# A change to a kernel

A Trainium2 kernel in raw Bass. Each change is traced through the code before it is run; then its result is given, and at the end why.

## The inputs

From the reference program:

~~~python
D_MODEL = 1024
BATCH = 1
SEQ = 128
DEPTH = 2
DEC_BATCH = 1
DEC_SEQ = 512
PAST_LEN = 128
GRID_W = 64
HEAD_DIM = 64
AXIS_DIM = HEAD_DIM // 2
GQA_HEADS = 8
GQA_KV_HEADS = 2
DIFF_HEADS = 4
FOURIER_GROUPS = 4
FOURIER_GROUP_DIM = 128
FOURIER_WIDTH = FOURIER_GROUPS * FOURIER_GROUP_DIM
GQA_WIDTH = GQA_HEADS * HEAD_DIM
GQA_KV_WIDTH = GQA_KV_HEADS * HEAD_DIM
DIFF_QK_WIDTH = DIFF_HEADS * 2 * HEAD_DIM
DIFF_V_WIDTH = DIFF_HEADS * 2 * HEAD_DIM
N_BRANCHES = 3
IN_WIDTH = (FOURIER_WIDTH + GQA_WIDTH + 2 * GQA_KV_WIDTH + 2 * DIFF_QK_WIDTH
            + DIFF_V_WIDTH + N_BRANCHES * D_MODEL)
N_EXPERTS = 16
N_EXPERT_GROUPS = 4
EXPERTS_PER_GROUP = N_EXPERTS // N_EXPERT_GROUPS
TOP_K = 2
D_EXPERT = 256
ROPE_THETA = 10000.0
Q_BLOCK = 128
EPS = 1e-6
kernel_name = 'hybrid_fourier_gqa_diffattn_moe_prefix_dit_step'
F32 = jnp.float32
~~~

## The kernel

This version passes the check below. Parts that the changes do not touch are left out, as marked.

~~~python
from contextlib import ExitStack
import numpy as np
import concourse.bass as bass
from concourse import mybir
F32 = mybir.dt.float32
F32R = mybir.dt.float32r
ALU = mybir.AluOpType
ACT = mybir.ActivationFunctionType
AX = mybir.AxisListType
P = 128
D = 1024
KD = D // P
DEPTH = 2
N_PROMPT, N_SAMPLE, N_PAST = 128, 512, 128
TOK = N_PROMPT + N_SAMPLE
TT = TOK // P
HALF = TOK // 2
# ... lines 18 to 20 left out
FG, FGD = 4, 128
BW = 512
IN_COLS = 2816
WC = 256
NE, NG, EPG = 16, 4, 4
DE = 256
EPS = 1e-6
NH = 3
CH_QG, CH_KVG, CH_QD, CH_KD, CH_VD, CH_GATE = 2, 4, 5, 7, 9, 11
N_WIN = CH_GATE
N_STREAM = N_WIN + 12 + 4
SCALE = HD ** -0.5
# ... lines 33 to 37 left out
GROUP = 10
PAD = 2 * GROUP - 2
def build(nc, a, debug=None):
    names = set()
    with ExitStack() as ctx:
        ctx.enter_context(nc.allow_non_contiguous_dma(reason="small strided loads"))
        base = (nc.sbuf_base + 63) // 64 * 64
        def at(name, shape, off, dt=F32):
            assert name not in names and off % 32 == 0
            names.add(name)
            return nc.alloc_sbuf_tensor_at(name, shape, dt, offset=base + off)
        K = 1024
        x_T = at("x_T", [P, KD, TOK], 0)
        h_hi = at("h_hi", [P, KD, TOK], 20 * K, F32R)
        h_lo = at("h_lo", [P, KD, TOK], 40 * K, F32R)
        o = 60 * K
        ident = at("ident", [P, P], o)
        ones = at("ones", [P, P], o + 512)
        cond_T = at("cond_T", [P, KD, 2], o + 1024)
        mod_T = [at(f"mod_T{i}", [P, 48, 2], off) for i, off in enumerate((o + 1088, o + 3072))]
        gain_T = at("gain_T", [P, 16], o + 1472)
        mul1 = at("mul1", [P, KD, 2], o + 1536)
# ... lines 60 to 68 left out
        eps = at("eps", [P, 1], o + 1664)
# ... lines 70 to 72 left out
        Z = o + 3840
        Z = (Z + 63) // 64 * 64
        LIMIT = nc.sbuf_usable_end - base
        psum = ctx.enter_context(nc.psum_tensor("psum", [P, 8, 512], F32))
        def pair(n):
            return psum[:, 2 * (n % 4):2 * (n % 4) + 2, :]
# ... lines 79 to 81 left out
        def sem(name):
            s = ctx.enter_context(nc.semaphore(name))
            sems.append(s)
            return s
# ... lines 86 to 90 left out
        n_t, n_h, n_hi, n_lo = (sem(x) for x in ("norm_scaled", "norm_h", "norm_hi", "norm_lo"))
# ... lines 92 to 114 left out
        def modulate_act(act, h, mul, shift, kc):
            act.wait_ge(n_t, kc + 1)
            for s, (c0, c1) in enumerate(((0, N_PROMPT), (N_PROMPT, TOK))):
                act.activation(h[:, kc % NH, c0:c1], h[:, kc % NH, c0:c1], ACT.Identity,
                               bias=shift[:, kc, s:s + 1], scale=mul[:, kc, s:s + 1]).then_inc(n_h, 1)
        def modulate_dve(dve, h, rstd):
            for kc in range(KD + 1):
                if kc < KD:
                    if kc >= NH:
                        dve.wait_ge(n_lo, kc - NH + 1)
                    dve.tensor_tensor(h[:, kc % NH, :], x_T[:, kc, :], rstd[:, :], ALU.mult).then_inc(n_t, 1)
                if kc >= 1:
                    dve.wait_ge(n_h, 2 * kc)
                    dve.tensor_copy(h_hi[:, kc - 1, :], h[:, (kc - 1) % NH, :]).then_inc(n_hi, 1)
# ... lines 129 to 132 left out
        def mm_split(pe, out, st_hi, st_lo, mv_hi, mv_lo, start, stop):
            for n, (st, mv) in enumerate(((st_hi, mv_hi), (st_hi, mv_lo), (st_lo, mv_hi))):
                for q, dst in enumerate(out):
                    mm = pe.matmul(dst, st, mv[q], start=start and n == 0, stop=stop and n == 2)
            return mm
        def add_gated(dve, f, src, gate, done):
            parts = ((0, 0, 0, P), (1, 0, P, HALF), (1, 1, 0, HALF))
# ... lines 140 to 209 left out
        m_0, m_c, m_mm, m_ev, m_tr, m_cp, m_done, m_l, m_sg, s_row, s_lay = (sem(x) for x in (
            "cond_pad_cleared", "cond_pad_ready", "mod_product", "mod_evacuated", "mod_turned", "mod_kept", "mod_done", "lambda_step",
            "subln_gain", "gain_rows_loaded", "layer_small_loaded"))
        M = Z
        raw = [at(f"raw{i}", [P, KD, WC], M + 8 * K * i) for i in range(2)]
        whi = [at(f"whi{i}", [P, KD, WC], M + 16 * K + 8 * K * i, F32R) for i in range(2)]
        wlo = [at(f"wlo{i}", [P, KD, WC], M + 32 * K + 8 * K * i, F32R) for i in range(2)]
# ... lines 217 to 223 left out
        R = M + 63 * K
        assert R + 25 * K <= LIMIT, (R + 25 * K, LIMIT)
        u_T = at("u_T", [P, FG, TOK], M + 10 * K)
# ... lines 227 to 233 left out
        var_mix = at("var_mix", [P, TOK], R + 5 * K)
        rstd_mix = at("rstd_mix", [P, TOK], R + 7680)
        h_mix = at("h_mix", [P, NH, TOK], R)
# ... lines 237 to 268 left out
        s_full, s_free = sem("psum_full"), sem("psum_free")
# ... lines 270 to 341 left out
        before = at("before", [P, P], Z + 143 * K + 256)
# ... lines 343 to 378 left out
        assert 2560 + 320 * 17 + 2560 <= 10592 and 11008 + 4 * P <= 12 * K and Z + 144 * K <= LIMIT
        y_ab = [at(f"y_ab{t}", [P, 2, D], (20 + 8 * t) * K if t < 4 else Z + 104 * K) for t in range(TT)]
        sq_e = [at(f"sq_e{i}", [P, KD, P], Z + (112 + 4 * i) * K) for i in range(2)]
        nx_ld = [sem(f"w_in_next_loaded{i}") for i in range(2)]
        nx_hi, nx_lo = sem("w_in_next_hi"), sem("w_in_next_lo")
# ... lines 384 to 389 stand in the diff
        f_t, f_sc, f_e, f_last, f_g, f_s = (sem(x) for x in (
            "out_turned", "out_scaled", "out_gained", "out_last", "out_gain_loaded", "out_stored"))
        def keep_turned(act, f):
            act.wait_ge(k_t, f + 1)
            act.activation(h_tok[:, :, :].rearrange("p t (l c h) -> p t l c h", l=KD, c=KD)[:, :, :, f, :],
# ... lines 395 to 401 stand in the diff
        x_lo = {r: sem(f"expert_{r}_lo") for r in "gu"}
        h_ld = [sem(f"h_sel_loaded{i}") for i in range(2)]
        y_st = [sem(f"y_sel_stored{i}") for i in range(2)]
        y_ld = [sem(f"y_rows_loaded{i}") for i in range(TT)]
        r_c, r_x, r_q, r_lg, r_lk, r_lt, r_sd, r_sg, r_st, r_rk = (sem(x) for x in (
            "route_consts_loaded", "x_gained_ready", "x_squared", "route_sums", "route_sums_kept", "route_sums_turned",
            "norm2_std", "router_scores", "routing_step", "ranks_ready"))
        c_sw, c_pe, c_dg, c_sh, c_kp = (sem(x) for x in (
            "shift_router_step", "shift_logits_ready", "shift_diag_ready", "shift_row_ready", "shift_row_kept"))
        k_t, k_a, k_d, k_s, k_pk = (sem(x) for x in ("x_gained_turned", "x_gained_kept", "h_tok_ready", "h_rows_written",
                                                     "first_rows_marked"))
        x_th, x_hh, x_hl, x_gu, x_sg, x_gt, x_ac, x_ta, x_ak, x_dn, x_y0, x_y1 = (sem(x) for x in (
            "h_sel_turned", "h_T_hi", "h_T_lo", "gate_up_ready", "gate_sigmoid_x", "gate_gated", "act_ready", "act_turned",
            "act_T_kept", "down_ready", "y_sel_first_half", "y_sel_second_half"))
        m_za, m_zb, m_zt = (sem(x) for x in ("y_a_scaled", "y_summed", "y_turned"))
        x_step = sem("moe_residual")
# ... lines 418 to 431 left out
        for layer in range(DEPTH):
            first, last = layer == 0, layer == DEPTH - 1
# ... lines 434 to 437 left out
            shift1, gate1 = mods[:, 0:8, :], mods[:, 16:24, :]
            shift2, gate2 = mods[:, 24:32, :], mods[:, 40:48, :]
            with nc.Block() as block:
                @block.sync
                def _(sp):
# ... lines 443 to 446 left out
                    def stream(i):
# ... lines 448 to 451 left out
                        elif i < N_WIN + 12:
                            m, b = divmod(i - N_WIN, 3)
                            c0 = IN_COLS + b * D + m * WC
# ... lines 455 to 478 left out
                    sp.dma_start(k_cache[:, 2:6, :], a["cache_diff_k"][0, layer].rearrange("n h m d -> n h (m d)")).then_inc(s_kc, 16)
                    sp.dma_start(v_tok[:, 0, 0:P], a["cache_gqa_v"][0, layer].rearrange("n h d -> n (h d)")).then_inc(s_cv, 16)
                    sp.dma_start(v_tok[:, 0, P:640], a["cache_diff_v"][0, layer].rearrange("n h d -> n (h d)")).then_inc(s_cv, 16)
# ... lines 482 to 484 left out
                    sp.dma_start(a["new_gqa_k"][0, layer].rearrange("n h d -> n (h d)"), k_out_g[:, :]).then_inc(s_store, 16)
                    sp.wait_ge(s_free, unit_no[("z", CH_VD + 1, 0)] + 1)
                    sp.dma_start(a["new_diff_k"][0, layer].rearrange("n h m d -> n (h m d)"), k_out_d[:, :]).then_inc(s_store, 16)
                    sp.dma_start(a["new_gqa_v"][0, layer].rearrange("n h d -> n (h d)"), v_tok[:, 5, 0:P]).then_inc(s_store, 16)
                    sp.dma_start(a["new_diff_v"][0, layer].rearrange("n h d -> n (h d)"), v_tok[:, 5, P:640]).then_inc(s_store, 16)
                    def load_rest(k):
# ... lines 491 to 495 left out
                        else:
                            sp.wait_ge(s_full, unit_no[("z", N_WIN - 1, TT - 1)] + 1)
                        l, c0 = rest_columns(k)
# ... lines 499 to 505 left out
                    for n in range(12):
                        m, b = divmod(n, 3)
                        if n == 0:
                            sp.wait_ge(t_pv, NA)
                            sp.wait_ge(t_o, NA)
                            if first:
# ... lines 512 to 515 left out
                        if n == 0 and first:
# ... lines 517 to 521 left out
                    if first:
                        sp.wait_ge(s_rows0, 16)
                @block.gpsimd
                def _(pool):
                    if first:
                        pool.memset(wr[:, KD * NE:(KD + 1) * NE], 0.0)
                        pool.memset(eps[:, :], EPS)
                        pool.memset(cond_pad[:, :, :], 0.0).then_inc(m_0, 1)
                    def lo(i):
                        pool.wait_ge(w_hi, i + 1 - ahead)
                        pool.tensor_tensor(wlo[i % 2][:, :, :], raw[i % 2][:, :, :], whi[i % 2][:, :, :].bitcast(F32),
                                           ALU.subtract).then_inc(w_lo, 1)
# ... lines 534 to 540 stand in the diff
                    for m in range(4):
                        for b in range(3):
                            if N_WIN + 3 * m + b + 2 < N_STREAM:
                                lo(N_WIN + 3 * m + b + 2)
                        for fc in range(2):
                            pool.wait_ge(g_hi, 2 * m + fc + 1)
                            pool.tensor_tensor(mg_lo[:, 2 * m + fc, :], mg[:, fc, :], mg_hi[:, 2 * m + fc, :].bitcast(F32),
                                               ALU.subtract).then_inc(g_lo, 1)
# ... lines 549 to 551 left out
                def _(act):
                    def hi(i):
                        act.wait_ge(w_ld[i % 2], 16 * (i // 2 + 1 - ahead // 2))
                        act.activation(whi[i % 2][:, :, :], raw[i % 2][:, :, :], ACT.Copy).then_inc(w_hi, 1)
                    if first:
# ... lines 557 to 562 left out
                    def small_loads():
                        act.dma_start(qk_gain[:, 0, :], a["gqa_q_norm"][layer].partition_broadcast(P)).then_inc(s_lay, 16)
                        act.dma_start(qk_gain[:, 1, :], a["gqa_k_norm"][layer].partition_broadcast(P)).then_inc(s_lay, 16)
                        act.dma_start(sub_raw[:, :], a["diff_subln_g"][layer].rearrange("(p a) -> p a", a=1)).then_inc(s_lay, 16)
                        act.dma_start(lam_c[:, :], a["c_lambda"][layer].partition_broadcast(P)).then_inc(s_lay, 16)
                        act.dma_start(lam_in[:, :, :, :].rearrange("p a b d -> p (a b) d"),
                                      a["diff_lambda"][layer].partition_broadcast(P)).then_inc(s_lay, 16)
                    if first:
                        small_loads()
                    if first:
# ... lines 573 to 576 left out
                        root(act, n1, var_mix)
                        hi(0)
                        hi(1)
                        for j in range(MC):
                            act.wait_ge(m_mm, j + 1)
                            if j >= 2:
# ... lines 583 to 597 stand in the diff
                            act.activation(ab[:, u[1] % 2, :], flat(n)[:, 0:6 * P], ACT.Copy).then_inc(s_free, 1)
                            if u[1] in (1, 2):
                                hi(u[1] + 1)
                        elif u[0] == "y":
                            act.activation(y_T[:, u[1], 0:P], pair(n)[:, 0, 0:P], ACT.Copy)
                            act.activation(y_T[:, u[1], P:TOK], pair(n)[:, 1, :], ACT.Copy).then_inc(s_free, 1)
                        elif u[0] == "kcache":
                            act.activation(k_T[:, :, 0:P], flat(n)[:, 0:6 * P].rearrange("p (c k) -> p c k", c=6),
                                           ACT.Copy).then_inc(s_free, 1)
                        elif u[0] == "z":
# ... lines 608 to 612 left out
                            if c == CH_KVG:
                                act.activation(v_tok[:, key_tile(t), 0:P], flat(n)[:, P:2 * P], ACT.Copy)
                                act.activation(z_s[:, i % 4, 0:P], flat(n)[:, 0:P], ACT.Copy).then_inc(s_free, 1)
                            elif c >= CH_VD:
                                c0 = P + (c - CH_VD) * WC
                                act.activation(v_tok[:, key_tile(t), c0:c0 + WC], flat(n)[:, 0:WC], ACT.Copy).then_inc(s_free, 1)
                            else:
                                if c in (CH_KD, CH_KD + 1) and t == 0:
                                    c0 = (c - CH_KD) * WC
                                    act.activation(k_out_d[:, c0:c0 + WC], flat(n)[:, 0:WC], ACT.Copy)
                                act.activation(z_s[:, i % 4, :], flat(n)[:, 0:WC], ACT.Copy).then_inc(s_free, 1)
                            if c < CH_QD:
# ... lines 625 to 627 left out
                                act.wait_ge(s_free, n + 1)
                                act.activation(z_q[:, 0:w], z_s[:, i % 4, 0:w], ACT.Square).then_inc(s_vs, 1)
                                act.wait_ge(s_vs, 3 * n_sqrt + 3)
                                act.activation(z_d[:, 0:w // HD], z_v[:, 0:w // HD], ACT.Sqrt).then_inc(s_va, 1)
# ... lines 632 to 634 left out
                        else:
# ... lines 636 to 638 left out
                            if c in (CH_QG, CH_QG + 1, CH_QD, CH_QD + 1):
                                q0 = 2 * (c - CH_QG) if c < CH_QD else 4 + 2 * (c - CH_QD)
                                act.activation(q_T[:, q0:q0 + 2, t * P:(t + 1) * P], src, ACT.Copy,
                                               scale=SCALE).then_inc(s_free, 1)
                            else:
                                k0 = 0 if c == CH_KVG else 2 + 2 * (c - CH_KD)
                                act.activation(k_T[:, k0:k0 + 2, kt * P:(kt + 1) * P], src, ACT.Copy).then_inc(s_free, 1)
# ... lines 646 to 656 left out
                    def keep_T(i):
                        n, w = (2 if att[i][0] == "g" else 1), keys_of(i)
                        act.wait_ge(t_tr, i + 1)
                        if i == 0:
                            act.wait_ge(w_lo, N_WIN + (1 if first else 2) - ahead)
                        if i >= 2:
                            act.wait_ge(t_pv, i - 1)
                        act.activation(prob_T[i % 2][:, 0:n, :, :].rearrange("p m t q -> p m (t q)")[:, :, 0:w],
                                       turned_probs[:, 0:n, 0:w], ACT.Copy).then_inc(t_pt, 1)
# ... lines 666 to 678 left out
                    act.activation(od_r[:, :], od_ss[:, :], ACT.Sqrt).then_inc(d_2, 1)
                    if first:
                        hi(N_WIN + 1)
                    for m in range(4):
                        for b in range(3):
                            for fc in range(2):
# ... lines 685 to 688 left out
                                act.activation(sig_m[:, g % 2, :].rearrange("p (a b) -> p a b", a=2),
                                               pair(g % 2)[:, :, 0:HALF], ACT.Sigmoid).then_inc(g_sig, 1)
                            if (m, b) == (0, 0):
                                for h in range(DH):
                                    act.wait_ge(d_t, h + 1)
                                    act.wait_ge(m_sg, 1)
                                    act.activation(q_T[:, 4 + h, :], flat(h % 2)[:, 0:TOK], ACT.Copy,
                                                   scale=sub_gain[:, 0:1]).then_inc(d_k, 1)
                            if first and (m, b) == (0, 2):
                                act.dma_start(h_rows.rearrange("(t p) d -> p t d", p=P),
                                              a["c_zero"].unsqueeze(1).to_broadcast([P, N_TILES, D])).then_inc(s_rows0, 16)
                            if N_WIN + 3 * m + b + 2 < N_STREAM:
                                hi(N_WIN + 3 * m + b + 2)
                        for fc in range(2):
                            act.wait_ge(g_acc, 4 * (m + 1))
                            act.activation(mg_hi[:, 2 * m + fc, :], mg[:, fc, :], ACT.Copy).then_inc(g_hi, 1)
# ... lines 705 to 709 left out
                    for f in range(KD):
                        act.wait_ge(o_add, f + 1)
                        act.activation(xm[:, f, 0:P], x_T[:, f, 0:P], ACT.Copy, scale=mul2[:, f, 0:1])
                        act.activation(xm[:, f, P:TOK], x_T[:, f, P:TOK], ACT.Copy, scale=mul2[:, f, 1:2]).then_inc(r_x, 1)
                        if f % 2 == 1 and N_WIN + 14 + f // 2 < N_STREAM:
                            hi(N_WIN + 14 + f // 2)
                        if 1 <= f <= 4:
                            s, hf = divmod(f - 1, 2)
                            act.wait_ge(c_sh, f)
                            act.activation(shift_row[:, s, :].rearrange("p (l m) -> p l m", l=KD)[:, :, hf * 64:(hf + 1) * 64],
                                           psum[:, 7, :].rearrange("p (m l) -> p l m", l=KD), ACT.Copy).then_inc(c_kp, 1)
                    act.activation(junk[:, 0:1], eps[:, :], ACT.Sqrt)
                @block.vector
                def _(dve):
                    def scaled_gain(mul, col, g0):
                        return dve.scalar_tensor_tensor(
                            out=mul[:, :, :], in0=mods[:, col:col + 8, :], scalar=1.0,
                            in1=gain_T[:, g0:g0 + 8].unsqueeze(2).to_broadcast([P, KD, 2]), op0=ALU.add, op1=ALU.mult)
                    if first:
# ... lines 729 to 731 left out
                        rstd_of(dve, n1, var_mix, rstd_mix)
                        dve.wait_ge(m_tr, 1)
                        dve.tensor_copy(gain_T[:, :], psum[:, 4, 0:16]).then_inc(m_cp, 1)
                        dve.tensor_copy(gain_1[:, :], psum[:, 4, 64:80])
                        dve.tensor_copy(bias_T[:, :, :], psum[:, 4, 0:P].rearrange("p (l c) -> p l c", l=DEPTH)[:, :, 16:64]).then_inc(m_cp, 1)
                        dve.wait_ge(m_cp, 2)
                        dve.wait_ge(m_tr, MC)
# ... lines 739 to 748 stand in the diff
                    dve.tensor_reduce(lam_s[:, :], lam_pr[:, :, :], AX.X, ALU.add).then_inc(m_l, 1)
                    dve.tensor_scalar(sub_gain[:, :], sub_raw[:, :], lam_c[:, 1:2], None, ALU.mult).then_inc(m_sg, 1)
                    dve.wait_ge(m_l, 3)
                    dve.tensor_tensor(lam_d[:, :], lam_e[:, 1:2], lam_e[:, 0:1], ALU.subtract).then_inc(m_l, 1)
                    dve.wait_ge(m_l, 4)
                    dve.tensor_tensor(neg_lam[:, :], lam_d[:, :], lam_c[:, 0:1], ALU.subtract).then_inc(m_l, 1)
# ... lines 755 to 758 left out
                    for g in range(FG):
                        dve.wait_ge(s_free, unit_no[("u", g)] + 1)
                        u_s = u_T[:, g, P:TOK]
                        dve.tensor_tensor(fold[:, 0, g, 1:2 * P], u_s[:, 1:2 * P], u_s[:, 4 * P - 1:2 * P:-1], ALU.add)
                        dve.tensor_tensor(fold[:, 1, g, 1:2 * P], u_s[:, 1:2 * P], u_s[:, 4 * P - 1:2 * P:-1], ALU.subtract)
# ... lines 764 to 772 left out
                    for i, (c, t) in enumerate(turned):
# ... lines 774 to 778 left out
                        dve.wait_ge(s_free, zn + 1)
                        if i >= 1:
                            dve.wait_ge(s_rope, i)
                        if i >= 4:
                            dve.wait_ge(s_full, unit_no[("x",) + turned[i - 4]] + 1)
                        if is_gqa(c):
                            dve.wait_ge(s_vs, 3 * n_sqrt + 1)
                            dve.tensor_reduce(z_ss[:, 0:nh], z_q[:, 0:w].rearrange("p (h d) -> p h d", d=HD),
                                              AX.X, ALU.add).then_inc(s_vs, 1)
                            dve.wait_ge(s_vs, 3 * n_sqrt + 2)
                            dve.tensor_scalar(z_v[:, 0:nh], z_ss[:, 0:nh], 1.0 / HD, EPS, ALU.mult, ALU.add).then_inc(s_vs, 1)
# ... lines 790 to 820 left out
                        else:
                            dve.tensor_tensor(outs[0], outs[0], tv, ALU.add).then_inc(s_rope, 1)
# ... lines 823 to 844 left out
                    def keep_mods(k0):
                        src = psum[:, 7, 256:256 + 4 * GROUP].rearrange("p (q u s) -> p u q s", q=2, s=2)
                        for u0, u1 in group_parts(k0):
                            l, c0 = rest_columns(k0 + u0)
                            c1 = c0 // P + 2 * (u1 - u0)
# ... lines 850 to 879 left out
                    if first:
                        dve.wait_ge(m2_cp, 1)
                        dve.tensor_copy(gain_T[:, :], gain_1[:, :]).then_inc(m2_cp, 1)
# ... lines 883 to 885 left out
                    dve.tensor_scalar(od_ss[:, :], od_ss[:, :], 1.0 / (2 * HD), EPS, ALU.mult, ALU.add).then_inc(d_1, 1)
                    dve.wait_ge(d_2, 1)
                    dve.reciprocal(od_ss[:, :], od_r[:, :]).then_inc(d_1, 1)
# ... lines 889 to 894 left out
                    for m in range(4):
                        for b in range(3):
                            for fc in range(2):
# ... lines 898 to 911 left out
                                if b > 0:
                                    dve.wait_ge(g_pfree, g + 1)
                                    dve.tensor_tensor(mg[:, fc, :], mg[:, fc, :], mg_t[:, :], ALU.add).then_inc(g_acc, 1)
# ... lines 915 to 921 left out
                    dve.tensor_reduce(swr[:, :, :], sw[:, :, :, :], AX.X, ALU.add).then_inc(c_sw, 1)
                    for f in range(KD):
# ... lines 924 to 928 left out
                        dve.tensor_tensor(sq2[:, f % 2, :], x_T[:, f, :], x_T[:, f, :], ALU.mult).then_inc(r_q, 1)
                        if f == 0:
                            dve.memset(top2[:, TT * NE:(TT + 1) * NE], 0.0)
                        if f == KD - 2:
                            dve.wait_ge(c_pe, 1)
                            dve.tensor_copy(crow[:, 0, :], psum[:, 7, 0:NE])
                            dve.tensor_copy(crow[:, 1:TT, :], psum[:, 7, NE:2 * NE].unsqueeze(1).to_broadcast([P, TT - 1, NE])).then_inc(c_sw, 1)
                @block.tensor
                def _(pe):
# ... lines 938 to 944 left out
                    if first:
# ... lines 946 to 949 left out
                        pe.transpose(psum[:, 4, 0:P], row_in[:, :], ident[:, :])
                        pe.wait_ge(m_c, 1)
                        for j in range(MC):
# ... lines 953 to 955 left out
                            for kc in range(KD):
                                q = kc % 4
                                mm = pe.matmul(psum[32 * q:32 * q + 32, j % 2, :], cond_pad[:, kc, PAD:PAD + 32], wm[j][:, kc, :],
                                               start=(kc < 4), stop=(kc >= 4))
                            mm.then_inc(m_mm, 1)
# ... lines 961 to 967 stand in the diff
                                pe.wait_ge(waits, kc + 1)
                            cs = slice(fc * P, (fc + 1) * P)
                            mm = mm_split(pe, [dst[:, 0, 0:HALF], dst[:, 1, 0:HALF]],
                                          whi[i % 2][:, kc, cs], wlo[i % 2][:, kc, cs],
                                          [mv_hi[:, kc, 0:HALF], mv_hi[:, kc, HALF:TOK]],
                                          [mv_lo[:, kc, 0:HALF], mv_lo[:, kc, HALF:TOK]], kc == 0, kc == KD - 1)
# ... lines 974 to 980 stand in the diff
                            mm = mm_split(pe, [pair(g)[:, 0, 0:HALF], pair(g)[:, 1, 0:HALF]],
                                          whi[g // 2][:, kc, cs], wlo[g // 2][:, kc, cs],
                                          [h_hi[:, kc, 0:HALF], h_hi[:, kc, HALF:TOK]],
# ... lines 984 to 989 stand in the diff
                        if u[0] == "u":
                            continue
                        elif u[0] == "ab":
                            g = u[1]
                            if g == 0:
                                pe.wait_ge(s_small, 16 * 4)
                            pe.wait_ge(s_fd, g + 2)
                            pe.matmul(flat(n)[:, 0:2 * P], u_T[:, g, 0:P], dft_ch[:, :], start=True, stop=True)
# ... lines 998 to 1003 left out
                            pe.matmul(flat(n)[:, 4 * P:5 * P], u_mid[:, g, :], dft_ch[:, 0:P],
                                      start=False, stop=True).then_inc(s_full, 1)
                        elif u[0] == "y":
                            g = u[1]
                            pe.wait_ge(s_free, unit_no[("ab", g)] + 1)
                            for part in range(2):
                                pe.matmul(pair(n)[:, 0, 0:P], ab[:, g % 2, part * P:(part + 1) * P], dft_pr[:, part, :],
                                          start=(part == 0), stop=(part == 1))
                            for part in range(2):
                                for j in range(2):
                                    k = 2 + 2 * part + j
                                    mm = pe.matmul(pair(n)[:, 1, :], ab[:, g % 2, k * P:(k + 1) * P], dft_tab[:, part, j, :],
                                                   start=(k == 2), stop=(k == 5))
                            mm.then_inc(s_full, 1)
                        elif u[0] == "kcache":
# ... lines 1019 to 1021 left out
                            mm.then_inc(s_full, 1)
                        elif u[0] == "z":
# ... lines 1024 to 1029 left out
                            mm.then_inc(s_full, 1)
                        else:
# ... lines 1032 to 1036 left out
                            mm.then_inc(s_full, 1)
# ... lines 1038 to 1058 left out
                    def turn_rest():
                        for q in range(2):
                            c0 = 256 + 2 * GROUP * q
# ... lines 1062 to 1140 left out
                    def route_sums(f):
                        pe.wait_ge(r_x, f + 1)
                        pe.wait_ge(r_q, f + 1)
                        for q in range(4):
                            c0, w = ((0, 3 * P), (3 * P, 2 * P))[q // 2]
# ... lines 1146 to 1271 left out
                def _(act):
                    def hi(i, r):
# ... lines 1274 to 1277 left out
                        act.activation(gu_hi[i % 2][:, n, :, :], gu_raw[i % 2][:, n, :, :], ACT.Copy).then_inc(x_hi[r], 1)
                    def h_high(i):
# ... lines 1280 to 1282 left out
                        act.activation(hT_hi[i % 2][:, :, :].rearrange("p k s -> p (k s)"), flat(1)[:, :],
                                       ACT.Copy).then_inc(x_hh, 1)
# ... lines 1285 to 1289 left out
                    def keep_y(i):
# ... lines 1291 to 1293 left out
                        act.activation(y_sel[i % 2][:, 0:512], psum[:, 5, :], ACT.Copy).then_inc(x_y0, 1)
                    def keep_act(i):
# ... lines 1296 to 1298 left out
                        act.activation(aT[i % 2][:, :, :].rearrange("p j s -> p (j s)"), psum[:, 4, 0:2 * P],
                                       ACT.Copy).then_inc(x_ak, 1)
# ... lines 1301 to 1303 left out
                    act.activation(std_t[:, 3:TT], turned_sums[:, 0:2, 96], ACT.Sqrt, bias=eps[:, :], scale=1.0 / D).then_inc(r_sd, 1)
# ... lines 1305 to 1329 left out
                    if not last:
                        act.wait_ge(x_lo["u"], N_TILES - 1)
                        for c in range(2):
                            act.wait_ge(nx_ld[c], 16)
                            act.activation(whi[c][:, :, :], raw[c][:, :, :], ACT.Copy).then_inc(nx_hi, 1)
                    def scale_a(t):
                        act.wait_ge(y_ld[t], 32)
                        act.activation(y_ab[t][:, 0, :], y_ab[t][:, 0, :], ACT.Copy, scale=w_ab[:, 0, t:t + 1]).then_inc(m_za, 1)
# ... lines 1338 to 1352 stand in the diff
                                scale_a(s + 1)
                            if 2 <= s < TT + 2:
                                t = s - 2
                                act.wait_ge(f_t, t + 1)
                                if t >= 1:
                                    act.wait_ge(e_sq, t)
                                act.activation(sq_f[:, :], flat(2 + t % 2)[:, :], ACT.Square, accum_out=f_ss[:, t:t + 1]).then_inc(e_sq, 1)
                            if 3 <= s < TT + 2:
                                t = s - 3
                                act.wait_ge(e_rstd, t + 1)
                                act.activation(y_tok[:, t, :], flat(2 + t % 2)[:, :], ACT.Copy, scale=f_rs[:, t:t + 1]).then_inc(f_sc, 1)
                            if 2 <= s < TT + 2:
                                t = s - 2
                                act.wait_ge(e_var, t + 1)
                                act.activation(f_sd[:, t:t + 1], f_v[:, t:t + 1], ACT.Sqrt).then_inc(e_std, 1)
                @block.vector
                def _(dve):
# ... lines 1370 to 1377 left out
                    def ranks(dst, v, n):
                        jj = v.unsqueeze(3).to_broadcast([P, n, 4, 4])
                        ii = v.unsqueeze(2).to_broadcast([P, n, 4, 4])
# ... lines 1381 to 1386 left out
                    def finish_rows(t):
                        s = int(t > 0)
                        dve.scalar_tensor_tensor(out=h_tok[:, t, :], in0=h_tok[:, t, :], scalar=rs2[:, t:t + 1], in1=shift_row[:, s, :],
                                                 op0=ALU.mult, op1=ALU.add).then_inc(k_d, 1)
# ... lines 1391 to 1467 left out
                    def lo(i, r):
# ... lines 1469 to 1472 left out
                        dve.tensor_tensor(gu_lo[i % 2][:, n, :, :], gu_raw[i % 2][:, n, :, :],
                                          gu_hi[i % 2][:, n, :, :].bitcast(F32), ALU.subtract).then_inc(x_lo[r], 1)
                    def h_low(i):
                        dve.wait_ge(x_hh, i + 1)
                        dve.tensor_tensor(hT_lo[i % 2][:, :, :].rearrange("p k s -> p (k s)"), flat(1)[:, :],
                                          hT_hi[i % 2][:, :, :].rearrange("p k s -> p (k s)").bitcast(F32),
                                          ALU.subtract).then_inc(x_hl, 1)
# ... lines 1480 to 1511 left out
                    if not last:
                        dve.wait_ge(x_gu, N_TILES)
                        for c in range(2):
                            dve.wait_ge(nx_hi, c + 1)
                            dve.tensor_tensor(wlo[c][:, :, :], raw[c][:, :, :], whi[c][:, :, :].bitcast(F32),
                                              ALU.subtract).then_inc(nx_lo, 1)
                    for t in range(TT + 4):
                        if t < TT:
                            dve.wait_ge(m_za, t + 1)
                            dve.scalar_tensor_tensor(out=y_ab[t][:, 0, :], in0=y_ab[t][:, 1, :], scalar=w_ab[:, 1, t:t + 1],
                                                     in1=y_ab[t][:, 0, :], op0=ALU.mult, op1=ALU.add).then_inc(m_zb, 1)
                        if last and 3 <= t < TT + 3:
                            dve.wait_ge(e_std, t - 2)
                            dve.reciprocal(f_rs[:, t - 3:t - 2], f_sd[:, t - 3:t - 2]).then_inc(e_rstd, 1)
                        if 1 <= t < TT + 1:
                            dve.wait_ge(m_zt, t)
                            s, cols = int(t > 1), slice((t - 1) * P, t * P)
                            for f in range(KD):
                                ins = dve.scalar_tensor_tensor(
# ... lines 1531 to 1536 stand in the diff
                    if last:
                        dve.wait_ge(f_g, 16)
                        dve.wait_ge(e_rstd, TT)
# ... lines 1540 to 1550 stand in the diff
                        if f >= 2:
                            pe.wait_ge(k_a, f - 1)
                        for t in range(TT):
                            mm = pe.transpose(flat(2 - 2 * (f % 2))[:, t * P:(t + 1) * P], xm[:, f, t * P:(t + 1) * P], ident[:, :])
                        mm.then_inc(k_t, 1)
                    turn_gained(0)
                    pe.wait_ge(r_lk, 1)
                    for j in range(2):
                        pe.transpose(psum[:, 3, j * P:(j + 1) * P], sums[:, j * P:(j + 1) * P], ident[:, :])
                    pe.transpose(psum[:, 3, 2 * P:2 * P + 64], sums[0:64, 2 * P:3 * P], ident[0:64, 0:64]).then_inc(r_lt, 1)
# ... lines 1561 to 1565 left out
                    for m in range(1, TT + 1):
                        mm = pe.matmul(psum[:, 2, m * NE:(TT + 1) * NE], ones[:, :], top2[:, 0:(TT + 1 - m) * NE],
# ... lines 1568 to 1571 left out
                    def turn_h(i):
                        pe.wait_ge(h_ld[i % 2], 16 * ((i + 1) // 2))
                        pe.wait_ge(x_hl, i)
                        for kc in range(KD):
                            mm = pe.transpose(flat(1)[:, kc * P:(kc + 1) * P], h_sel[i % 2][:, kc * P:(kc + 1) * P], ident[:, :])
# ... lines 1577 to 1592 left out
                    def down(i):
                        pe.wait_ge(x_ak, i + 1)
                        pe.wait_ge(d_ld[i % 3], 16 * (i // 3 + 1))
                        for hf in range(2):
                            if i >= 1:
                                pe.wait_ge(x_y1 if hf else x_y0, i)
                            cs = slice(hf * 512, (hf + 1) * 512)
# ... lines 1600 to 1603 left out
                    def turn_act(i):
# ... lines 1605 to 1607 left out
                        for j in range(2):
                            mm = pe.transpose(psum[:, 4, j * P:(j + 1) * P], act_x[i % 2][:, j * P:(j + 1) * P], ident[:, :])
# ... lines 1610 to 1627 left out
                        if i >= 1:
                            down(i - 1)
                    turn_act(N_TILES - 1)
                    down(N_TILES - 1)
                    pe.wait_ge(x_y0, N_TILES)
                    pe.wait_ge(x_y1, N_TILES)
# ... lines 1634 to 1640 stand in the diff
                        if t >= 2:
                            pe.wait_ge(f_sc, t - 1)
                        for f in range(KD):
                            mm = pe.transpose(flat(2 + t % 2)[:, f * P:(f + 1) * P], x_T[:, f, t * P:(t + 1) * P], ident[:, :])
                        mm.then_inc(f_t, 1)
                    for t in range(TT):
                        pe.wait_ge(m_zb, t + 1)
                        if t >= 2:
                            pe.wait_ge(x_step, t - 1)
                        for f in range(KD):
                            mm = pe.transpose(flat(t % 2)[:, f * P:(f + 1) * P], y_ab[t][:, 0, f * P:(f + 1) * P], ident[:, :])
                        mm.then_inc(m_zt, 1)
                        if t >= 1:
                            if last:
                                turn_x(t - 1)
                            else:
                                sum_tile(t - 1)
# ... lines 1658 to 1664 stand in the diff
    c = {"c_ident": np.eye(P, dtype=f), "c_ones": np.ones((P, P), f)}
    j = np.arange(4)
    c["c_row_sum"] = np.array([[float(p % 32 == s) for s in range(2 * GROUP)] for p in range(P)], f)
    c["c_tie"] = np.where(j[None, :] < j[:, None], f(0), np.finfo(f).tiny).astype(f)
    init = [0.8 - 0.6 * np.exp(-0.3 * l) for l in range(DEPTH)]
# ... lines 1670 to 1672 left out
    c["c_zero"] = np.zeros((P, D), f)
    c["c_iota"] = np.arange(1, P + 1).astype(f)
    c["c_before"] = np.triu(np.ones((P, P), f), 1)
# ... lines 1676 to 1719 left out
~~~

## The check

Each version is built for the chip and then run in the instruction-level simulator with its race detector on. The run must end, and the outputs must be finite and agree with the reference within bounds. A version can fail by a data race, a semaphore race, a deadlock, NaN or inf, wrong values, a read of memory that it has not written, or a refusal by the build. The simulator fills memory that was never written with NaN and refuses most reads of bytes that still belong to an earlier tile.

## Change 1, to the kernel above

~~~diff
--- before.py
+++ after.py
@@ -384,6 +384,11 @@
         e_sq, e_sum, e_var, e_std, e_rstd = (sem(x) for x in (
             "residual_squared", "squares_summed", "residual_var", "residual_std", "residual_rstd"))
         y_tok = at("y_tok", [P, TT, D], Z)
+        TA = 3
+        parts = ((0, TA * P), (TA * P, TOK))
+        n_a, n_b, n_u, n_sq, n_sum = (sem(x) for x in ("norm_first_part", "norm_second_part", "u_first_part_ready", "last_tile_squared", "last_tile_summed"))
+        e_diag = at("rstd_diag_e", [P, TT, P], 56 * K)
+        e_sd, e_rs = (at(f"residual_{x}_tok", [P, TT], Z + 126 * K + 128 + 32 * i) for i, x in enumerate(("std", "rstd")))
         fin_bc = at("fin_bc", [P, D], 56 * K)
         sq_f = at("sq_f", [P, D], Z + 112 * K)
         f_ss, f_v, f_sd, f_rs = (at(f"final_{x}", [P, TT], Z + 126 * K + 32 * i) for i, x in enumerate(("ss", "var", "std", "rstd")))
@@ -395,7 +400,29 @@
                            flat(2 - 2 * (f % 2))[:, 0:TOK].rearrange("p (t h l) -> p t l h", t=TT, l=KD), ACT.Copy).then_inc(k_a, 1)
         turned_sums = psum[:, 3, 0:3 * P].rearrange("p (j c) -> p j c", c=P)
         def stat(t):
-            return psum[:, 5, 0:P] if t == 0 else psum[:, 6, (t - 1) * P:t * P]
+            return psum[:, 6, t:t + 1] if t < TA else psum[:, 7, t:t + 1]
+        def squares_act(act, t):
+            act.wait_ge(x_step, t + 1)
+            act.activation(sq_e[t % 2][:, :, :], x_T[:, :, t * P:(t + 1) * P], ACT.Square).then_inc(e_sq, 1)
+        def std_act(act, part, done):
+            t0, t1 = parts[part][0] // P, parts[part][1] // P
+            act.activation(e_sd[:, t0:t1], psum[:, 6 + part, t0:t1], ACT.Sqrt, bias=eps[:, :], scale=1.0 / D).then_inc(done, 1)
+        def spread_dve(dve, part, done, n0):
+            t0, t1 = parts[part][0] // P, parts[part][1] // P
+            dve.wait_ge(done, n0 + 1)
+            dve.reciprocal(e_rs[:, t0:t1], e_sd[:, t0:t1]).then_inc(done, 1)
+            dve.wait_ge(done, n0 + 2)
+            dve.tensor_tensor(e_diag[:, t0:t1, :], ident[:, :].unsqueeze(1).to_broadcast([P, t1 - t0, P]),
+                              e_rs[:, t0:t1].unsqueeze(2).to_broadcast([P, t1 - t0, P]), ALU.mult).then_inc(done, 1)
+        def spread_pe(pe, part, done, n0):
+            t0, t1 = parts[part][0] // P, parts[part][1] // P
+            pe.wait_ge(done, n0 + 3)
+            pe.matmul(psum[:, 4 + part, 0:(t1 - t0) * P], ones[:, :], e_diag[:, t0:t1, :].rearrange("p t c -> p (t c)"),
+                      start=True, stop=True).then_inc(done, 1)
+        def spread_act(act, part, done, n0):
+            c0, c1 = parts[part]
+            act.wait_ge(done, n0 + 4)
+            act.activation(rstd_mix[:, c0:c1], psum[:, 4 + part, 0:c1 - c0], ACT.Copy).then_inc(done, 1)
         gu_ld = [sem(f"expert_gate_up_loaded{i}") for i in range(2)]
         d_ld = [sem(f"expert_down_loaded{i}") for i in range(3)]
         x_hi = {r: sem(f"expert_{r}_hi") for r in "gu"}
@@ -534,7 +561,7 @@
                     if first:
                         lo(0)
                         lo(1)
-                    for kc in range(KD):
+                    for kc in range(KD if first else 0):
                         modulate_pool(pool, h_mix, kc)
                     for i in range(2, N_WIN + 2):
                         lo(i)
@@ -583,15 +610,36 @@
                                 act.wait_ge(m_tr, j - 1)
                             act.activation(mod_rows[:, j % 2, :], psum[:, j % 2, :], ACT.Copy).then_inc(m_ev, 1)
                     for kc in range(KD):
-                        modulate_act(act, h_mix, mul1, shift1, kc)
+                        if first:
+                            modulate_act(act, h_mix, mul1, shift1, kc)
+                    def parts_act():
+                        act.activation(sq_e[(TT - 1) % 2][:, :, :], x_T[:, :, (TT - 1) * P:TOK], ACT.Square).then_inc(n_sq, 1)
+                        for p in range(2):
+                            for kc in range(KD):
+                                if p == 0 and kc == 2:
+                                    act.wait_ge(n_sum, 1)
+                                    std_act(act, 1, n_b)
+                                if p == 0 and kc == 6:
+                                    spread_act(act, 1, n_b, 0)
+                                act.wait_ge(n_t, KD * p + kc + 1)
+                                for s, (c0, c1) in enumerate(((0, P), (P, TA * P)) if p == 0 else ((0, 0), parts[1])):
+                                    if c1 > c0:
+                                        act.activation(h_mix[:, kc % NH, c0:c1], h_mix[:, kc % NH, c0:c1], ACT.Identity,
+                                                       bias=shift1[:, kc, s:s + 1], scale=mul1[:, kc, s:s + 1]).then_inc(n_h, 1)
+                        for g in range(FG):
+                            act.wait_ge(n_u, g + 1)
+                            act.activation(u_T[:, g, 0:TA * P], pair(g)[:, 0, 0:TA * P], ACT.Copy)
                     if not first:
+                        parts_act()
                         small_loads()
                     act.wait_ge(m_l, 2)
                     act.activation(lam_e[:, :], lam_s[:, :], ACT.Exp).then_inc(m_l, 1)
                     n_sqrt = 0
                     for n, u in enumerate(units):
                         act.wait_ge(s_full, n + 1)
-                        if u[0] == "u":
+                        if u[0] == "u" and not first:
+                            act.activation(u_T[:, u[1], TA * P:TOK], pair(n)[:, 1, 0:TOK - TA * P], ACT.Copy).then_inc(s_free, 1)
+                        elif u[0] == "u":
                             act.activation(u_T[:, u[1], :].rearrange("p (a b) -> p a b", a=2), pair(n)[:, :, 0:HALF],
                                            ACT.Copy).then_inc(s_free, 1)
                         elif u[0] == "ab":
@@ -739,10 +787,32 @@
                         dve.tensor_tensor(mods[:, 0:MB2, :], psum[:, 5, 0:2 * MB2].rearrange("p (c s) -> p c s", s=2),
                                           bias_T[:, 0, 0:MB2].unsqueeze(2).to_broadcast([P, MB2, 2]), ALU.add).then_inc(m_cp, 1)
                         dve.wait_ge(m_cp, 3)
-                    scaled_gain(mul1, 8, 0).then_inc(m_done, 1)
+                    if first:
+                        scaled_gain(mul1, 8, 0).then_inc(m_done, 1)
                     if first:
                         dve.wait_ge(n1[4], 1)
-                    modulate_dve(dve, h_mix, rstd_mix)
+                    def part_dve(p):
+                        c0, c1 = parts[p]
+                        for kc in range(KD + 1):
+                            if kc < KD:
+                                if kc >= NH:
+                                    dve.wait_ge(n_lo, KD * p + kc - NH + 1)
+                                dve.tensor_tensor(h_mix[:, kc % NH, c0:c1], x_T[:, kc, c0:c1], rstd_mix[:, c0:c1], ALU.mult).then_inc(n_t, 1)
+                            if kc >= 1:
+                                s = KD * p + kc
+                                dve.wait_ge(n_h, 2 * kc if p == 0 else 2 * KD + kc)
+                                dve.tensor_copy(h_hi[:, kc - 1, c0:c1], h_mix[:, (kc - 1) % NH, c0:c1]).then_inc(n_hi, 1)
+                                dve.wait_ge(n_hi, s)
+                                dve.tensor_tensor(h_lo[:, kc - 1, c0:c1], h_mix[:, (kc - 1) % NH, c0:c1],
+                                                  h_hi[:, kc - 1, c0:c1].bitcast(F32), ALU.subtract).then_inc(n_lo, 1)
+                            if p == 0 and kc == 3:
+                                spread_dve(dve, 1, n_b, 0)
+                    if first:
+                        modulate_dve(dve, h_mix, rstd_mix)
+                    else:
+                        part_dve(0)
+                        dve.wait_ge(n_b, 5)
+                        part_dve(1)
                     dve.wait_ge(s_lay, 16 * 5)
                     dve.tensor_tensor(lam_pr[:, :, :], lam_in[:, :, 0, :], lam_in[:, :, 1, :], ALU.mult).then_inc(m_l, 1)
                     dve.wait_ge(m_l, 1)
@@ -961,7 +1031,8 @@
                             if j >= 1:
                                 turn_mod(j - 1)
                         turn_mod(MC - 1)
-                    pe.wait_ge(m_done, 1)
+                    if first:
+                        pe.wait_ge(m_done, 1)
                     def feature_major(dst, i, fc, mv_hi, mv_lo, waits=None):
                         for kc in range(KD):
                             if waits is not None:
@@ -974,7 +1045,7 @@
                         return mm
                     if first:
                         pe.wait_ge(w_lo, 2)
-                    for kc in range(KD):
+                    for kc in range(KD if first else 0):
                         pe.wait_ge(n_lo, kc + 1)
                         for g in range(FG):
                             cs = slice(g % 2 * P, (g % 2 + 1) * P)
@@ -984,6 +1055,26 @@
                                           [h_lo[:, kc, 0:HALF], h_lo[:, kc, HALF:TOK]], kc == 0, kc == KD - 1)
                             if kc == KD - 1:
                                 mm.then_inc(s_full, 1)
+                    def project_part(p):
+                        c0, c1 = parts[p]
+                        for kc in range(KD):
+                            pe.wait_ge(n_lo, KD * p + kc + 1)
+                            if p == 0 and kc == 3:
+                                spread_pe(pe, 1, n_b, 0)
+                            for g in range(FG):
+                                cs = slice(g % 2 * P, (g % 2 + 1) * P)
+                                mm = mm_split(pe, [pair(g)[:, p, 0:c1 - c0]], whi[g // 2][:, kc, cs], wlo[g // 2][:, kc, cs],
+                                              [h_hi[:, kc, c0:c1]], [h_lo[:, kc, c0:c1]], kc == 0, kc == KD - 1)
+                                if kc == KD - 1:
+                                    mm.then_inc(s_full if p else n_u, 1)
+                    if not first:
+                        for f in range(KD):
+                            if f == 0:
+                                pe.wait_ge(n_sq, 1)
+                            mm = pe.matmul(stat(TT - 1), sq_e[(TT - 1) % 2][:, f, :], ones[:, 0:1], start=(f == 0), stop=(f == KD - 1))
+                        mm.then_inc(n_sum, 1)
+                        project_part(0)
+                        project_part(1)
                     for n, u in enumerate(units):
                         if n >= 4:
                             pe.wait_ge(s_free, n - 3)
@@ -1338,15 +1429,16 @@
                     scale_a(0)
                     if not last:
                         scale_a(1)
-                        for t in range(TT):
+                        for t in range(TT - 1):
                             if t + 2 < TT:
                                 scale_a(t + 2)
-                            act.wait_ge(x_step, t + 1)
                             if t >= 2:
                                 act.wait_ge(e_sum, t - 1)
-                            act.activation(sq_e[t % 2][:, :, :], x_T[:, :, t * P:(t + 1) * P], ACT.Square).then_inc(e_sq, 1)
-                        act.wait_ge(e_var, 2)
-                        act.activation(var_mix[:, :], var_mix[:, :], ACT.Sqrt).then_inc(e_std, 1)
+                            squares_act(act, t)
+                            if t == TA - 1:
+                                act.wait_ge(e_sum, TA)
+                                std_act(act, 0, n_a)
+                        spread_act(act, 0, n_a, 0)
                     else:
                         for s in range(TT + 3):
                             if s + 1 < TT:
@@ -1531,6 +1623,8 @@
                                     out=x_T[:, f, cols], in0=flat((t - 1) % 2)[:, f * P:(f + 1) * P], scalar=gate2[:, f, s:s + 1],
                                     in1=x_T[:, f, cols], op0=ALU.mult, op1=ALU.add)
                             ins.then_inc(x_step, 1)
+                            if not last and t == TA + 1:
+                                spread_dve(dve, 0, n_a, 0)
                         if last and 2 <= t < TT + 2:
                             dve.wait_ge(e_sq, t - 1)
                             dve.tensor_scalar(f_v[:, t - 2:t - 1], f_ss[:, t - 2:t - 1], 1.0 / D, EPS, ALU.mult, ALU.add).then_inc(e_var, 1)
@@ -1540,11 +1634,10 @@
                         dve.scalar_tensor_tensor(out=y_tok[:, TT - 1, :], in0=flat(2 + (TT - 1) % 2)[:, :], scalar=f_rs[:, TT - 1:TT],
                                                  in1=fin_bc[:, :], op0=ALU.mult, op1=ALU.mult).then_inc(f_last, 1)
                     else:
-                        dve.wait_ge(e_sum, TT)
-                        dve.tensor_scalar(var_mix[:, 0:P], psum[:, 5, 0:P], 1.0 / D, EPS, ALU.mult, ALU.add).then_inc(e_var, 1)
-                        dve.tensor_scalar(var_mix[:, P:TOK], psum[:, 6, :], 1.0 / D, EPS, ALU.mult, ALU.add).then_inc(e_var, 1)
-                        dve.wait_ge(e_std, 1)
-                        dve.reciprocal(rstd_mix[:, :], var_mix[:, :]).then_inc(e_rstd, 1)
+                        nxt = mod_T[layer + 1]
+                        dve.scalar_tensor_tensor(
+                            out=mul1[:, :, :], in0=nxt[:, 8:16, :], scalar=1.0,
+                            in1=gain_T[:, 0:8].unsqueeze(2).to_broadcast([P, KD, 2]), op0=ALU.add, op1=ALU.mult)
                 @block.tensor
                 def _(pe):
                     def turn_gained(f):
@@ -1634,7 +1727,7 @@
                     def sum_tile(t):
                         pe.wait_ge(e_sq, t + 1)
                         for f in range(KD):
-                            mm = pe.matmul(stat(t), ones[:, :], sq_e[t % 2][:, f, :], start=(f == 0), stop=(f == KD - 1))
+                            mm = pe.matmul(stat(t), sq_e[t % 2][:, f, :], ones[:, 0:1], start=(f == 0), stop=(f == KD - 1))
                         mm.then_inc(e_sum, 1)
                     def turn_x(t):
                         pe.wait_ge(x_step, t + 1)
@@ -1658,7 +1751,7 @@
                     if last:
                         turn_x(TT - 1)
                     else:
-                        sum_tile(TT - 1)
+                        spread_pe(pe, 0, n_a, 0)
             clear()
 def constants():
     f = np.float32
~~~

### Trace

1. Hunks in order.
- Names: `TA = 3`, `parts` = (0,384),(384,640); semaphores n_a, n_b, n_u, n_sq, n_sum; `e_diag` at 56K (2560 B); `e_sd`, `e_rs` at Z+126K+128 and +160 (20 B each).
- `stat(t)` becomes one column of bank 6 (t<3) or bank 7; std and spread helpers use banks 6/7 and 4/5.
- Pool: `modulate_pool` only when first.
- Act: `parts_act` (tile 4 square, modulate by part, early u_T copy); unit "u" copies the rest.
- DVE: `part_dve`; `scaled_gain` and PE's m_done wait only when first.
- PE: `project_part` into pair(g)[:,p].
- End of layer 0: Act squares tiles 0..3, std of part 0, spread; DVE spread at t=4 and next mul1; PE sum operands swapped, final `spread_pe`.

2. Chain n_a in layer 0. Does it deadlock? Act at t=2 squares tile 2 after x_step 3, waits e_sum 3, then Sqrt gives n_a=1. PE at t=3 transposes tile 3, then `sum_tile(2)` waits e_sq 3, giving e_sum 3. DVE at t=4 first gives m_zb 5 (m_za 5 comes from scale_a(4) at the start of Act's t=2), waits m_zt 4, increments x_step to 4, then `spread_dve` waits n_a 1 and raises it to 2 and 3. PE at t=4 has m_zb 5, runs `sum_tile(3)` with e_sq 4 (Act t=3, x_step 4), then waits n_a 3 and gives 4. Act waits 4 and gives 5. DVE t=5 gets m_zt 5 and completes tile 4. Every wait has an earlier producer.

3. PSUM in layer 0. Does Act's read of bank 6 collide with a sum? Tiles 0..2 sum into bank 6; Act waits e_sum 3, and tile 3 goes to bank 7. The product goes to bank 4, while residual transposes use flat(0), flat(1), banks 0..3. Each group's start clears has_written bits over its bank but not data, as the Trainium skill's PSUM page states, and groups are sequential; columns 0..2 stay. No conflict.

4. Is swapping operands right? stationary sq_e[:,f,:] has 128 token columns and moving ones[:,0:1] one column, so the output is [token,1] = sum over the feature partitions. Eight f accumulate 1024 features. Sqrt(1/D·sum+eps), reciprocal on DVE, diagonal, then ones^T @ diag gives rstd of token c on every partition. N is 384 or 256, within a bank. Values agree.

5. Layer 1, n_b chain. PE: n_sq 1, then column 4 of bank 7, n_sum 1. Act: kc 0,1; at kc=2 waits n_sum, Sqrt of bank 7 columns 3:5, n_b=1. DVE at kc=3: n_lo 1, n_h 6 (Act kc=2 done), then spread_dve to n_b 3. PE at kc=3 needs n_lo 4, which DVE gives at kc=4 with n_h 8; then n_b 3 is present, giving 4. Act at kc=6 waits 4; its kc 3..5 need n_t 4..6, which DVE gives without that product. Act gives 5; DVE waits 5 before part 1. No cycle.

6. Semaphore totals. Part 0: n_h gets two per kc, 16 at the end; part 1 one per kc, DVE waits 16+kc. n_t, n_lo and n_hi run 1..8 then 9..16, matching KD*p+kc. n_lo's Pool increments are off in layer 1, and `clear()` stands between layers. Counts agree.

7. PSUM in layer 1. Part 0 writes banks 0,2,4,6; the stat sits in 7, the spread in 5. Part 1 writes 1,3,5,7, first needing n_lo 9, hence n_b 5, after Act read banks 7 and 5. Column 3 of bank 7 survives part 0. Act reads bank 2g after n_u g+1 while PE writes bank 2g+1. Unit "ab" reuses pair(0) after s_free 1, incremented by Act's copy that follows all four early copies in its strict FIFO. Closed.

8. e_diag over h_lo. h_lo starts at 40K; tiles 3,4 of e_diag are at relative bytes 17920..18944, the start of h_lo[7] (7·2560=17920). DVE writes h_lo[7] of part 0 at kc=8 after n_h 16, behind Act's n_b 4 wait, so PE has read the diagonal. Tiles 0..2 were read in the earlier block. Ordered.

9. sq_e[0], Z+112K..116K, written by Act at the start of layer 1 while DVE writes h_mix slots 0 and 1 with no wait. Do they overlap? h_mix is at R = M+63K. M begins as Z, but u_T at M+10K would then lie over raw[1] and whi[0]; lines 217 to 223 are left out and apparently move it. If M=Z+48K, h_mix is Z+111K..118.5K and overlaps sq_e[0], a race. If M=Z+56K, R=Z+119K and R+25K=Z+144K, equal to the other printed bound; sq_e[0] is clear of h_mix. The deciding line is unseen.

10. Further test of that layout. With R=Z+119K, slot 2 is Z+124K..126.5K and rstd_mix starts at 126.5K. e_sd and e_rs, up to Z+126K+180, fall in slot 2's columns from 544, part 1 only, written after n_b 5, when they are dead. That fits the chosen addresses exactly. v_tok tile 0 would be filled by the SP queue, but its place is not printed. In the first layout rstd_mix would overlap sq_e[1]; even there spread_act follows sum_tile(3) through n_a 4.

11. u_T and mul1. The early copies write u_T columns 0:384, the unit copy 384:640; all 640 are covered before s_free. mul1 for layer 1 is written in layer 0's last block from mod_T[1] and gain_T, which `dve.tensor_copy(gain_T[:, :], gain_1[:, :])` refreshed in the first block; the old mul1 is no longer read there. The block end separates it from Act's use.

12. Operand rules. DVE's new two-input operations start at partition 0 and read SBUF; Act reads PSUM and writes SBUF; no Pool operand is in PSUM. fp32 matmuls use fp32 ones and diag. eps was set in layer 0. Legal.

13. Weighing: semaphores, banks and values close. The riskiest access is tile 4's square into sq_e[0] beside h_mix; `h_mix = at("h_mix", [P, NH, TOK], R)` closes it if R is Z+119K, which the two bounds suggest. The forecast is a pass, with a data race as the likeliest alternative.

Verdict before the run: it passes the check (chance of passing: 68 in 100).

### Result

The version passed the check. It also gave the right result on a Trainium2 chip.

## Why change 1 passed

A near version failed with a data race:

~~~text
RaceCondition: Single-core race (core 0)
WRITE(final_ss_215) without proper synchronization with prior op READ(final_ss_215) which is DVE instruction #1706, but this WRITE is only synchronized with DVE instructions through #1696.
Prior Instruction I-18979 : DVE TensorScalarPtr wait:S[residual_squared]>=1 out=[dt.float32@final_var_216_set:[[5, 128], [1, 1]]] in=[dt.float32@final_ss_215_set:[[5, 128], [1, 1]], 0.0009765625, 0.000001] op0=AluOpType.mult reverse0=False op1=AluOpType.add reverse1=False apply_transpose=False is_tensor_scalar_addr=False is_scalar_tensor_tensor=False is_tensor_tensor_scan=False negate_second_output=False  update:S[residual_var]++1
[cut]
~~~

From that version to this one:

~~~diff
--- before.py
+++ after.py
@@ -387,5 +387,5 @@
         TA = 3
         parts = ((0, TA * P), (TA * P, TOK))
-        n_a, n_b, n_u = sem("norm_first_part"), sem("norm_second_part"), sem("u_first_part_ready")
+        n_a, n_b, n_u, n_sq, n_sum = (sem(x) for x in ("norm_first_part", "norm_second_part", "u_first_part_ready", "last_tile_squared", "last_tile_summed"))
         e_diag = at("rstd_diag_e", [P, TT, P], 56 * K)
         e_sd, e_rs = (at(f"residual_{x}_tok", [P, TT], Z + 126 * K + 128 + 32 * i) for i, x in enumerate(("std", "rstd")))
@@ -614,9 +614,9 @@
                             modulate_act(act, h_mix, mul1, shift1, kc)
                     def parts_act():
-                        act.activation(sq_e[(TT - 1) % 2][:, :, :], x_T[:, :, (TT - 1) * P:TOK], ACT.Square).then_inc(e_sq, 1)
+                        act.activation(sq_e[(TT - 1) % 2][:, :, :], x_T[:, :, (TT - 1) * P:TOK], ACT.Square).then_inc(n_sq, 1)
                         for p in range(2):
                             for kc in range(KD):
                                 if p == 0 and kc == 2:
-                                    act.wait_ge(e_sum, 1)
+                                    act.wait_ge(n_sum, 1)
                                     std_act(act, 1, n_b)
                                 if p == 0 and kc == 6:
@@ -1071,7 +1071,7 @@
                         for f in range(KD):
                             if f == 0:
-                                pe.wait_ge(e_sq, 1)
+                                pe.wait_ge(n_sq, 1)
                             mm = pe.matmul(stat(TT - 1), sq_e[(TT - 1) % 2][:, f, :], ones[:, 0:1], start=(f == 0), stop=(f == KD - 1))
-                        mm.then_inc(e_sum, 1)
+                        mm.then_inc(n_sum, 1)
                         project_part(0)
                         project_part(1)
~~~

The easiest break was the count of `e_sq`. In the last layer it already has a user: Act's `accum_out=f_ss[:, t:t+1]).then_inc(e_sq, 1)`, which DVE meets with `dve.wait_ge(e_sq, t - 1)` from t=2, so threshold 1 must mean that column 0 of `f_ss` is written. The new square of tile 4 runs in that layer's first block, and the printed `clear()` stands only at the end of the layer. The line that keeps the count right is `.then_inc(n_sq, 1)` in `parts_act`, with `pe.wait_ge(n_sq, 1)`.

The near version raised `e_sq` there instead. The count entered the final block at 1, so each DVE wait could pass one square early. The message shows it: I-18979 has `wait:S[residual_squared]>=1` and reads `final_ss`, and a later write of it is not ordered behind that read. The write is likely Act's accumulator output for tile 0; the message does not name it.

The rule comes from the code and the message: a `wait_ge` threshold counts every increment since the clear. `n_sum` gives the PE sum its own count likewise; the printed last-layer lines show no second user of `e_sum`.

The trace in hindsight. The forecast was right. Steps 5 to 8 decided it: the `n_b` chain, the part counts, the banks and the `e_diag` overlap recount correctly (17920 to 18944 against `h_lo[7]` at 17920). The decisive risk is a gap: step 6 counts n_h, n_t, n_lo and n_hi but never asks why tile 4's square and sum avoid `e_sq` and `e_sum`, and the "semaphores" that step 13 closes omit it.

Steps 9 and 10 rest on left-out lines: the second value of M, and hence of R, is a guess, and the place of `v_tok` is not printed. The passing run settles the doubt: no race between `sq_e[0]` and `h_mix` was found, and the chip result was right. The offset itself stays unseen.

To carry over. When a change adds work that signals a semaphore in an earlier block of the same layer, list every later wait on that semaphore before its next clear and check that each threshold still stands for its own producer.
